# A change to a kernel

A Trainium2 kernel in Tile. Each change is traced through the code before it is run; then its result is given, and at the end why.

## The inputs

From the reference program:

~~~python
D_MODEL = 1024
BATCH = 1
SEQ = 512
DEPTH = 1
GRID_W = 64
HEAD_DIM_A = 128
N_Q_HEADS_A = 8
N_KV_HEADS_A = 2
ROPE_THETA = 10000.0
Q_BLOCK = 128
HEAD_DIM_B = 64
N_HEADS_PER_DIL = 4
DIL_PAIRS = ((128, 1), (512, 4), (2048, 16))
N_HEADS_B = N_HEADS_PER_DIL * len(DIL_PAIRS)
BAND_BLOCK = 64
N_REL_BUCKETS = 32
REL_MAX_DIST = 1024
D_FF = 4 * D_MODEL
D_PLE = 256
NORM_EPS = 1e-6
NEG_INF = -1e30
SPLIT_SIZES = (
    N_Q_HEADS_A * HEAD_DIM_A,
    N_KV_HEADS_A * HEAD_DIM_A,
    N_KV_HEADS_A * HEAD_DIM_A,
    N_HEADS_B * HEAD_DIM_B,
    N_HEADS_B * HEAD_DIM_B,
    N_HEADS_B * HEAD_DIM_B,
    D_MODEL,
    D_MODEL,
)
D_IN_PROJ = sum(SPLIT_SIZES)
MEM_LEN = 256
RET_HEADS = 4
RET_HEAD_DIM = 128
RET_WIDTH = RET_HEADS * RET_HEAD_DIM
DIFF_HEADS = 4
DIFF_HALF_DIM = 64
DIFF_V_DIM = 2 * DIFF_HALF_DIM
DIFF_WIDTH = DIFF_HEADS * DIFF_V_DIM
MIX_WIDTH = RET_WIDTH + DIFF_WIDTH
IN_COLS = 4 * RET_WIDTH + 3 * DIFF_WIDTH
MEM_HEADS = 4
D_FF_2 = 2816
EPS = 1e-6
def setup_inputs(seed=0):
    out = dict(first_inputs(seed))
    for name, value in second_inputs(seed + 1).items():
        if name != "x":
            out[name + "_2"] = value
    return out
def setup_inputs(seed=0):
    import zlib
    import numpy as np
    out = dict(_drawn_inputs(seed))
    spreads = {}
    factors = {'norm_mix_g': 6.079,
     'b_gate': 8.0,
     'q_norm_g': 8.0,
     'k_norm_g': 8.0,
     'norm_ple_g': 7.14,
     'norm_ffn1_2': 5.686,
     'ret_norm_2': 8.0,
     'diff_q_norm_2': 8.0,
     'diff_k_norm_2': 8.0,
     'diff_norm_2': 8.0,
     'norm_mem_q_2': 8.0,
     'norm_mem_kv_2': 8.0,
     'mem_q_norm_2': 8.0,
     'mem_k_norm_2': 8.0,
     'norm_ffn2_2': 8.0,
     'norm_out_2': 2.88}
    for name, (base, spread) in spreads.items():
        noise = np.random.default_rng([zlib.crc32(name.encode()), seed]).standard_normal(out[name].shape)
        drawn = base * np.exp(spread * noise) if base else spread * noise
        out[name] = __import__('jax').numpy.asarray(drawn.astype(out[name].dtype))
    for name, factor in factors.items():
        out[name] = (out[name] * factor).astype(out[name].dtype)
    return out
~~~

## The kernel

This version passes the check below. Parts that the changes do not touch are left out, as marked.

~~~python
import math
from contextlib import ExitStack
import numpy as np
import concourse.bass as bass
import concourse.tile as tile
from concourse import mybir
F32 = mybir.dt.float32
F32R = mybir.dt.float32r
I32 = mybir.dt.int32
AF = mybir.ActivationFunctionType
ALU = mybir.AluOpType
AX = mybir.AxisListType
PSUM = bass.MemoryType.PSUM
DRAM = bass.MemoryType.DRAM
S = 512
D = 1024
P = 128
ML = 256
EPS = 1e-6
NEG = -1e30
MAGIC = float(0x5F3759DF)
LAM_INIT = 0.8 - 0.6 * math.exp(-0.3 * 0)
# ... lines 23 to 30 left out
def t5_bucket(rel):
    nb = 16
    ret = (rel > 0).astype(np.int32) * nb
# ... lines 34 to 40 left out
def constants():
# ... lines 42 to 60 left out
    on = off % 4 == 0
# ... lines 62 to 72 left out
    c["alibi"] = np.ascontiguousarray(al.transpose(1, 0, 2))
# ... lines 74 to 77 left out
    c["decay"] = np.ascontiguousarray(dec.transpose(1, 0, 2).astype(f))
    return c
class Build:
    def __init__(self, tc, ins, out, dbg=None):
        self.tc, self.nc, self.ins, self.out = tc, tc.nc, ins, out
# ... lines 83 to 86 left out
    def pool(self, name, bufs=1, space=None, side=None):
# ... lines 88 to 92 left out
        return self.tc.tile_pool(name=name, bufs=bufs, **kw)
    def chunk(self, name, c0, nc_, k0, nk):
        nc = self.nc
        n = nc_ * nk
        src = self.ins["wts"][self.off:self.off + P * n].rearrange("(p n) -> p n", p=P)
        self.off += P * n
        self.specs.append((name, c0, nc_, k0, nk))
        r = self.wr.tile([P, 1024], F32, tag="wraw", name="wraw")
        nc.sync.dma_start(r[:, :n], src)
        h = self.wh.tile([P, 1024], F32R, tag="whi", name="whi")
        l = self.wh.tile([P, 1024], F32R, tag="wlo", name="wlo")
        nc.scalar.activation(h[:, :n], r[:, :n], AF.Copy)
        nc.vector.tensor_tensor(l[:, :n], r[:, :n], h[:, :n].bitcast(F32), ALU.subtract)
        return (h[:, :n].rearrange("p (k c) -> p k c", k=nk),
                l[:, :n].rearrange("p (k c) -> p k c", k=nk))
    def mm3(self, ps, lh, ll, rh, rl, first, last):
        m = self.nc.tensor.matmul
        m(ps, lh, rh, start=first, stop=False)
        m(ps, lh, rl, start=False, stop=False)
        m(ps, ll, rh, start=False, stop=last)
    def gps(self, n=512):
        t = self.pg.tile([P, 512], F32, tag="g", name="g")
        return t[:, :n] if n != 512 else t
    def sps(self):
        return self.ps.tile([P, 512], F32, tag="s", name="s")
    def aps(self):
        return self.pt.tile([P, 512], F32, tag="a", name="a")
    def weave(self, main, fill, ratio, lead=0.0):
# ... lines 121 to 126 stand in the diff
                    if d is None:
                        break
                    debt -= d
            for _ in fill:
                pass
    def gemmT(self, w, u, ps, k0=0, first=True, last=True, cs=slice(0, 128)):
        h, l = w
        nk = h.shape[1]
        for k in range(nk):
            uh, ul = u[k0 + k]
            self.mm3(ps, h[:, k, cs], l[:, k, cs], uh, ul, first and k == 0, last and k == nk - 1)
    def gemmN(self, w, u, tok, ps, k0, first, last):
        h, l = w
        nk = h.shape[1]
        for k in range(nk):
            uh, ul = u[k0 + k]
            self.mm3(ps, uh[:, tok], ul[:, tok], h[:, k, :], l[:, k, :], first and k == 0, last and k == nk - 1)
    def split(self, src, hi, lo, scale=None):
        nc = self.nc
        if scale is None:
            nc.scalar.activation(hi, src, AF.Copy)
            nc.vector.tensor_tensor(lo, src, hi.bitcast(F32), ALU.subtract)
        else:
            nc.scalar.activation(hi, src, AF.Copy, scale=scale)
            nc.vector.scalar_tensor_tensor(lo, src, scale, hi.bitcast(F32), ALU.mult, ALU.subtract)
    def rsqrt(self, v, n, tag="rs"):
        nc = self.nc
        y = self.sm.tile([P, n], F32, tag=f"{tag}y{n}", name="rsy")
        w = self.sm.tile([P, n], F32, tag=f"{tag}w{n}", name="rsw")
        nc.vector.tensor_scalar(y.bitcast(I32), v.bitcast(I32), -0.5, MAGIC, ALU.mult, ALU.add)
        for _ in range(3):
            nc.vector.scalar_tensor_tensor(w, y, -0.5, y, ALU.mult, ALU.mult)
            nc.vector.tensor_tensor(w, w, v, ALU.mult)
            nc.vector.scalar_tensor_tensor(y, w, 1.5, y, ALU.add, ALU.mult)
        return y
    def small(self, n, tag):
        return self.sm.tile([P, n], F32, tag=f"{tag}{n}", name=tag)
    def transpose(self, out, in_):
        k = in_.shape[0]
        self.nc.tensor.transpose(out, in_, self.ident[:k, :k])
    def squares(self, x, k, acc, scale=None, n=512):
        nc = self.nc
        sq = self.sc.tile([P, 512], F32, tag="sq", name="sq")
        kw = {} if scale is None else {"scale": scale}
        if k == 0:
            nc.scalar.activation(acc[:, :n], x, AF.Square, **kw)
        else:
            nc.scalar.activation(sq[:, :n], x, AF.Square, **kw)
            nc.vector.tensor_tensor(acc[:, :n], acc[:, :n], sq[:, :n], ALU.add)
    def acc_tile(self):
        return self.sc.tile([P, 512], F32, tag="acc", name="acc", bufs=1)
    def stats(self, acc, nb=4):
        nc = self.nc
        ps = self.aps()
        for b in range(nb):
            nc.tensor.matmul(ps[:, b:b + 1], acc[:, b * P:(b + 1) * P], self.ones[:, 0:1], start=True, stop=True)
        v = self.small(nb, "stv")
        nc.vector.tensor_scalar(v, ps[:, :nb], 1.0 / D, EPS, ALU.mult, ALU.add)
        return v
    def bcast(self, col, pool=None, tag="rb"):
        nc = self.nc
        dg = self.sc.tile([P, 4, P], F32, tag="sq", name="dg")
        nc.vector.tensor_tensor(dg, self.ident.unsqueeze(1).to_broadcast([P, 4, P]),
                                col.unsqueeze(2).to_broadcast([P, 4, P]), ALU.mult)
        ps = self.aps()
        nc.tensor.matmul(ps, self.ones, dg.rearrange("p a b -> p (a b)"), start=True, stop=True)
        rb = (pool or self.rbp).tile([P, 512], F32, tag=tag, name=tag)
        nc.scalar.activation(rb, ps, AF.Copy)
        return rb
    def new_u(self, n=512):
        h = self.up.tile([P, 512], F32R, tag="uh", name="uh")
        l = self.up.tile([P, 512], F32R, tag="ul", name="ul")
        return h[:, :n], l[:, :n]
    def norm(self, x, gname, want_b=True, n=512):
        g = self.vec[gname]
        acc = self.acc_tile()
        u = []
        for k in range(8):
            h, l = self.new_u(n)
            self.split(x[k], h, l, scale=g[:, k:k + 1])
            u.append((h, l))
        for k in range(8):
            self.squares(x[k], k, acc, n=n)
        col = self.rsqrt(self.stats(acc, n // P), n // P, "n")
        rb = self.bcast(col) if want_b else None
        return u, col, rb
    def tmp(self, n=512):
        t = self.tp.tile([P, 512], F32, tag="t", name="t")
        return t[:, :n] if n != 512 else t
    def mark(self, name):
        pass
# ... lines 218 to 220 left out
    def run(self):
        tc, nc, es, ins = self.tc, self.nc, self.es, self.ins
# ... lines 223 to 227 left out
        self.sc = es.enter_context(self.pool("sc", bufs=2))
        self.rbp = es.enter_context(self.pool("rb", bufs=1))
        self.tp = es.enter_context(self.pool("tp", bufs=4))
        self.dp = es.enter_context(tc.tile_pool(name="dp", bufs=1, space=DRAM))
        self.pg = es.enter_context(self.pool("pg", bufs=3, space=PSUM))
        self.ps = es.enter_context(self.pool("ps", bufs=3, space=PSUM))
# ... lines 234 to 237 left out
        self.vec = {n: vecs[:, i * 8:(i + 1) * 8] for i, n in enumerate(VEC)}
# ... lines 239 to 251 left out
    def block1(self):
        tc, nc, ins = self.tc, self.nc, self.ins
        L = ExitStack()
        R = ExitStack()
        qk = L.enter_context(self.pool("qk", bufs=12))
        with ExitStack() as X:
            xp = X.enter_context(self.pool("x0", bufs=8, side="right"))
            xs = []
# ... lines 260 to 265 left out
            u, rcol, rb = self.norm(xs, "norm_mix_g")
# ... lines 267 to 293 left out
        qT, kT = [], []
        for part, lst in ((0, qT), (1, kT)):
# ... lines 296 to 309 left out
        for g in range(3):
            ws = [self.chunk("w_in", 1536 + 1536 + g * 256, 256, 4 * j, 4) for j in range(2)]
# ... lines 312 to 330 left out
        def att_b():
            units = [(h, a) for h in range(4) for a in range(4)]
            st = {}
            b12 = {}
            for n in range(len(units) + 2):
                if n < len(units):
# ... lines 337 to 347 left out
                    qs = slice(a * P, (a + 1) * P)
# ... lines 349 to 353 left out
                    sc = bp.tile([P, 768], F32, tag="scb", name="scb")
# ... lines 355 to 359 left out
                if 0 <= n - 2 < len(units):
# ... lines 361 to 364 left out
                    qs = slice(a * P, (a + 1) * P)
                    po = self.aps()
                    hc = slice(h * 64, (h + 1) * 64)
# ... lines 368 to 396 left out
            junk = self.sc.tile([P, 512], F32, tag="sq", name="junk")
# ... lines 398 to 471 left out
        self.weave(att_b(), gemm_a(), 1.25, lead=0.0)
        R.close()
        R = ExitStack()
# ... lines 475 to 496 left out
                    pr = pp.tile([P, S], F32, tag="pr", name="pr", bufs=4)
# ... lines 498 to 513 left out
                        pts[m // 2] = (pp.tile([P, 4, 256], F32R, tag="pth", name="pth"),
                                       pp.tile([P, 4, 256], F32R, tag="ptl", name="ptl"))
# ... lines 516 to 534 left out
        self.weave(att_a(), gemm_gb(), 0.72, lead=1.0)
# ... lines 536 to 538 left out
        M = ExitStack()
        mp = M.enter_context(self.pool("mp", bufs=8, side="right"))
# ... lines 541 to 579 left out
        xs = []
# ... lines 581 to 593 left out
        u, rcol, rb = self.norm(xs, "norm_mlp_g")
# ... lines 595 to 615 left out
        u, rcol, rb = self.norm(xs, "norm_ple_g")
# ... lines 617 to 640 left out
    def open_x(self, side=None, bufs=9):
        self.xes = ExitStack()
        self.xp = self.xes.enter_context(self.pool("x", bufs=bufs, side=side))
    def softmax(self, src, dst, scale=None):
        nc = self.nc
        mx, l = self.small(1, "mx"), self.small(1, "l")
        nc.vector.tensor_reduce(mx, src, AX.X, ALU.max)
        if scale is None:
            nc.vector.tensor_scalar(mx, mx, -1.0, None, ALU.mult)
            nc.scalar.activation(dst, src, AF.Exp, bias=mx, accum_out=l)
        else:
            nc.vector.tensor_scalar(mx, mx, scale, -1.0, ALU.mult, ALU.mult)
            nc.scalar.activation(dst, src, AF.Exp, bias=mx, scale=scale, accum_out=l)
        nc.vector.reciprocal(l, l)
        nc.vector.tensor_scalar(dst, dst, l, None, ALU.mult)
# ... lines 656 to 686 left out
    def block2(self, xs):
        tc, nc, ins = self.tc, self.nc, self.ins
# ... lines 689 to 715 left out
        for k in range(8):
            nc.vector.scalar_tensor_tensor(xs[k], xs[k], gf[:, k:k + 1], rb1, ALU.mult, ALU.mult)
        self.dump("x_b1", xs[0])
        xn = []
        def natural(m, ps):
            t = self.xp.tile([P, S], F32, tag="x", name="x")
            nc.vector.scalar_tensor_tensor(t.rearrange("c (p a) -> c a p", a=4), ps.rearrange("c (a p) -> c a p", a=4), 0.5,
                                           xs[m].rearrange("c (a p) -> c a p", a=4), ALU.mult, ALU.add)
            xn.append(t)
        self.swiglu(xs, u, rb2, "ffn1", natural)
        xs = xn
        self.dump("x_ffn1", xs[0])
        xs = self.hybrid(xs)
        self.dump("x_hyb", xs[0])
        self.memory(xs)
        self.dump("x_mem", xs[0])
        u, rcol, rb = self.norm(xs, "norm_ffn2_2")
        self.swiglu(xs, u, rb, "ffn2", None)
        self.mark("last_norm")
        go = self.vec["norm_out_2"]
        acc = self.acc_tile()
        for k in range(8):
            self.squares(xs[k], k, acc)
        rb = self.bcast(self.rsqrt(self.stats(acc), 4, "n"))
        for k in range(8):
            t = self.tmp()
            nc.vector.scalar_tensor_tensor(t, xs[k], go[:, k:k + 1], rb, ALU.mult, ALU.mult)
            nc.sync.dma_start(self.out[k * P:(k + 1) * P, :], t)
    def hybrid(self, xs):
        tc, nc, ins = self.tc, self.nc, self.ins
        u, rcol, rb = self.norm(xs, "norm_mix_2")
        xscr = self.dp.tile([D, S], F32, name="xscr")
        for k in range(8):
            nc.sync.dma_start(xscr[k * P:(k + 1) * P, :], xs[k])
        self.xes.close()
        L = ExitStack()
        do_p = L.enter_context(self.pool("do"))
        doT = [(do_p.tile([P, S], F32R, name=f"doh{i}"), do_p.tile([P, S], F32R, name=f"dol{i}")) for i in range(4)]
        rv_p = L.enter_context(self.pool("rv"))
        R = ExitStack()
        dp = R.enter_context(self.pool("dp", bufs=2, side="right"))
        lamv = dp.tile([P, 4, 64], F32, tag="lamv", name="lamv", bufs=1)
        nc.scalar.dma_start(lamv, ins["rows"][0:1, 384:640].rearrange("o (a b) -> o a b", a=4).partition_broadcast(P))
        lp = self.small(2, "lp")
        for n in range(2):
            j = self.small(64, "lj")
            nc.vector.tensor_tensor(j, lamv[:, 2 * n, :], lamv[:, 2 * n + 1, :], ALU.mult)
            nc.vector.tensor_reduce(lp[:, n:n + 1], j, AX.X, ALU.add)
        nc.scalar.activation(lp, lp, AF.Exp)
        nlam = do_p.tile([P, 1], F32, name="nlam")
        nc.vector.tensor_tensor(nlam, lp[:, 1:2], lp[:, 0:1], ALU.subtract)
        nc.vector.tensor_scalar(nlam, nlam, -LAM_INIT, None, ALU.add)
        gq = dp.tile([P, 2, 64], F32, tag="dgq", name="dgq", bufs=1)
        nc.scalar.dma_start(gq, ins["rows"][0:1, 256:384].rearrange("o (a b) -> o a b", a=2).partition_broadcast(P))
        gqk = dp.tile([P, 64], F32, tag="gqk", name="gqk", bufs=1)
# ... lines 771 to 776 stand in the diff
        for part, lst in ((0, dqT), (1, dkT)):
            ws = [self.chunk("w_in_2", 2048 + part * 512, 512, 2 * j, 2) for j in range(4)]
            ms = dp.tile([P, 4, 8], F32, tag=f"dms{part}", name=f"dms{part}", bufs=1)
            nat = []
            for a in range(4):
                ps = self.gps()
                for j in range(4):
                    self.gemmN(ws[j], u, slice(a * P, (a + 1) * P), ps, 2 * j, j == 0, j == 3)
# ... lines 785 to 791 stand in the diff
                else:
                    nc.scalar.activation(t, ps, AF.Copy)
                nat.append(t)
# ... lines 795 to 801 stand in the diff
                for a in range(4):
                    n3 = nat[a].rearrange("p (h d) -> p h d", d=64)
                    nc.vector.tensor_tensor(n3, n3, s[:, a].unsqueeze(2).to_broadcast([P, 8, 64]), ALU.mult)
            for i in range(4):
                ps = self.aps()
                for a in range(4):
                    self.transpose(ps[:, a * P:(a + 1) * P], nat[a][:, i * P:(i + 1) * P])
                t = dp.tile([P, S], F32, tag=f"dT{part}", name=f"dT{part}", bufs=4)
                nc.scalar.activation(t, ps, AF.Copy)
                lst.append(t)
        ws = [self.chunk("w_in_2", 3072, 512, 2 * j, 2) for j in range(4)]
        for a in range(4):
            ps = self.gps()
# ... lines 815 to 935 stand in the diff
            ps = self.gps()
            h, l = w
            order = [4, 5, 6, 7, 0, 1, 2, 3]
            for n, k in enumerate(order):
                self.mm3(ps, h[:, k, :], l[:, k, :], allo[k][0], allo[k][1], n == 0, n == 7)
            x0 = self.tmp()
# ... lines 942 to 974 stand in the diff
            nc.vector.tensor_scalar(v, ms.rearrange("p a h -> p (a h)"), 1.0 / 256, EPS, ALU.mult, ALU.add)
            y = self.rsqrt(v, 4, "mk")
            nc.vector.tensor_tensor(y.rearrange("p (a h) -> p a h", a=2), y.rearrange("p (a h) -> p a h", a=2),
                                    mcol.unsqueeze(2).to_broadcast([P, 2, 2]), ALU.mult)
            for a in range(2):
                for h in range(2):
                    tt = nat[a][:, h * 256:(h + 1) * 256]
                    nc.vector.tensor_scalar(tt, tt, y[:, a * 2 + h:a * 2 + h + 1], None, ALU.mult)
            for i in range(4):
                ps = self.aps()
# ... lines 985 to 1064 stand in the diff
    pm = perm()
    a["xT"] = np.ascontiguousarray(np.asarray(inputs["x"])[0][pm].T)
    a["pT"] = np.ascontiguousarray(np.asarray(inputs["p"])[0, 0][pm].T)
    a["memT"] = np.ascontiguousarray(np.asarray(inputs["mem_2"])[0].T)
    cols = [np.asarray(inputs[n]).reshape(-1, P).T for n in VEC + SMALL]
    a["vecs"] = np.ascontiguousarray(np.concatenate(cols, 1))
    a["rows"] = np.ascontiguousarray(np.concatenate([np.asarray(inputs[n]).reshape(1, -1) for n in ROWS], 1))
    a["rel_bias"] = np.ascontiguousarray(np.asarray(inputs["rel_bias"]))
    a.update(constants())
    return a
def pack(inputs, specs):
    w = {}
    out = []
    for name, c0, n, k0, nk in specs:
        if name not in w:
            t = np.asarray(inputs[name])
            w[name] = t[0] if t.ndim == 3 else t
        out.append(w[name][k0 * P:(k0 + nk) * P, c0:c0 + n].reshape(nk, P, n).transpose(1, 0, 2).reshape(-1))
    return np.concatenate(out)
def kernel(**inputs):
    import concourse.bacc as bacc
    from concourse.bass_utils import run_bass_kernel_spmd
    nc = bacc.Bacc("TRN2", target_bir_lowering=False, num_devices=1)
    arrays = host_arrays(inputs)
    ins = {n: nc.dram_tensor(f"in_{n}", v.shape, F32, kind="ExternalInput").ap() for n, v in arrays.items()}
    ins["wts"] = nc.dram_tensor("in_wts", (NW,), F32, kind="ExternalInput").ap()
    out = nc.dram_tensor("out_0_dram", (D, S), F32, kind="ExternalOutput").ap()
    with tile.TileContext(nc) as tc:
        b = Build(tc, ins, out)
# ... lines 1094 to 1098 left out
~~~

## The check

Each version is built for the chip and then run in the instruction-level simulator with its race detector on. The run must end, and the outputs must be finite and agree with the reference within bounds. A version can fail by a data race, a semaphore race, a deadlock, NaN or inf, wrong values, a read of memory that it has not written, or a refusal by the build. The simulator fills memory that was never written with NaN and refuses most reads of bytes that still belong to an earlier tile. Tile gives a tile its slot at its first write; tiles of one tag take their slots in the order in which the code first writes them, while other ready work may be reordered; a deadlock over slots is found when the kernel is built.

## Change 1, to the kernel above

~~~diff
--- before.py
+++ after.py
@@ -121,6 +121,10 @@
         debt = lead
         with self.tc.manual_schedule(engines={mybir.EngineType.PE}):
             for c in main:
+                if callable(c):
+                    while not c():
+                        debt -= next(fill)
+                    continue
                 debt += c * ratio
                 while debt > 0:
                     d = next(fill, None)
@@ -771,6 +775,7 @@
         nc.vector.scalar_tensor_tensor(gqk, gq[:, 0], 0.125, gq[:, 1], ALU.mult, ALU.mult)
         alibi = dp.tile([P, 4, 512], F32, tag="alibi", name="alibi", bufs=1)
         nc.scalar.dma_start(alibi, ins["alibi"])
+        self.mark("dqkv")
         dqT, dkT = [], []
         dv = dp.tile([P, 4, 512], F32, tag="dv", name="dv", bufs=1)
         scales = []
@@ -785,7 +790,7 @@
                 sq = self.sc.tile([P, 512], F32, tag="sq", name="sq")
                 nc.scalar.activation(sq, ps, AF.Square, scale=rcol[:, a:a + 1])
                 nc.vector.tensor_reduce(ms[:, a, :], sq.rearrange("p (h d) -> p h d", d=64), AX.X, ALU.add)
-                t = dp.tile([P, 512], F32, tag="dnat", name="dnat", bufs=4)
+                t = self.tmp()
                 if part == 1:
                     nc.vector.tensor_tensor(t.rearrange("p (h d) -> p h d", d=64), ps.rearrange("p (h d) -> p h d", d=64),
                                             gqk.unsqueeze(1).to_broadcast([P, 8, 64]), ALU.mult)
@@ -795,7 +800,7 @@
             v = self.small(32, "dv")
             nc.vector.tensor_scalar(v, ms.rearrange("p a h -> p (a h)"), 1.0 / 64, EPS, ALU.mult, ALU.add)
             y = self.rsqrt(v, 32, "d")
-            s = dp.tile([P, 4, 8], F32, tag=f"dsc{part}", name=f"dsc{part}", bufs=1)
+            s = dp.tile([P, 4, 8], F32, tag=f"dscl{part}", name=f"dscl{part}", bufs=1)
             nc.vector.tensor_tensor(s, y.rearrange("p (a h) -> p a h", a=4), rcol.unsqueeze(2).to_broadcast([P, 4, 8]), ALU.mult)
             scales.append(s)
             if part == 1:
@@ -815,121 +820,169 @@
             for j in range(4):
                 self.gemmN(ws[j], u, slice(a * P, (a + 1) * P), ps, 2 * j, j == 0, j == 3)
             nc.scalar.activation(dv[:, a, :], ps, AF.Copy, scale=rcol[:, a:a + 1])
-        self.mark("differential_attention")
-        for b in range(4):
-            nk = (b + 1) * P
-            qs = slice(b * P, (b + 1) * P)
-            on = dp.tile([P, 512], F32, tag="don", name="don", bufs=1)
-            om = self.small(4, "dom")
-            for h in range(4):
-                pr = []
-                rl = []
-                for m in range(2):
+        def att_d():
+            units = [(b, h) for b in range(4) for h in range(4)]
+            st, ons, oms, late = {}, {}, {}, {}
+            for n in range(len(units) + 6):
+                if n < len(units):
+                    b, h = units[n]
+                    nk = (b + 1) * P
+                    qs = slice(b * P, nk)
+                    pr, rl = [], []
+                    for m in range(2):
+                        ps = self.sps()
+                        r = slice(64 * m, 64 * m + 64)
+                        nc.tensor.matmul(ps[:, :nk], dqT[h][r, qs], dkT[h][r, :nk], start=True, stop=True)
+                        sc = dp.tile([P, 512], F32, tag="dsc", name="dsc", bufs=5)
+                        nc.vector.scalar_tensor_tensor(sc[:, :nk], ps[:, :nk], scales[0][:, b, 2 * h + m:2 * h + m + 1],
+                                                       alibi[:, h, 512 - nk:], ALU.mult, ALU.add)
+                        mx, l = self.small(1, "mx"), self.small(1, "l")
+                        nc.vector.tensor_reduce(mx, sc[:, :nk], AX.X, ALU.max)
+                        nc.vector.tensor_scalar(mx, mx, -1.0, None, ALU.mult)
+                        nc.scalar.activation(sc[:, :nk], sc[:, :nk], AF.Exp, bias=mx, accum_out=l)
+                        rr = self.small(1, f"rl{m}")
+                        nc.vector.reciprocal(rr, l)
+                        pr.append(sc)
+                        rl.append(rr)
+                    nc.vector.tensor_tensor(rl[1], rl[1], nlam, ALU.mult)
+                    nc.vector.tensor_scalar(pr[0][:, :nk], pr[0][:, :nk], rl[0], None, ALU.mult)
+                    nc.vector.scalar_tensor_tensor(pr[0][:, :nk], pr[1][:, :nk], rl[1], pr[0][:, :nk], ALU.mult, ALU.add)
+                    st[n] = pr[0]
+                    yield 0.43 * (b + 1)
+                if n in late:
+                    b, on = late.pop(n)
                     ps = self.aps()
-                    r = slice(64 * m, 64 * m + 64)
-                    nc.tensor.matmul(ps[:, :nk], dqT[h][r, qs], dkT[h][r, :nk], start=True, stop=True)
-                    sc = dp.tile([P, 512], F32, tag="dsc", name="dsc", bufs=3)
-                    nc.vector.scalar_tensor_tensor(sc[:, :nk], ps[:, :nk], scales[0][:, b, 2 * h + m:2 * h + m + 1],
-                                                   alibi[:, h, 512 - nk:], ALU.mult, ALU.add)
-                    mx, l = self.small(1, "mx"), self.small(1, "l")
-                    nc.vector.tensor_reduce(mx, sc[:, :nk], AX.X, ALU.max)
-                    nc.vector.tensor_scalar(mx, mx, -1.0, None, ALU.mult)
-                    nc.scalar.activation(sc[:, :nk], sc[:, :nk], AF.Exp, bias=mx, accum_out=l)
-                    rr = self.small(1, f"rl{m}")
-                    nc.vector.reciprocal(rr, l)
-                    pr.append(sc)
-                    rl.append(rr)
-                nc.vector.tensor_tensor(rl[1], rl[1], nlam, ALU.mult)
-                nc.vector.tensor_scalar(pr[0][:, :nk], pr[0][:, :nk], rl[0], None, ALU.mult)
-                nc.vector.scalar_tensor_tensor(pr[0][:, :nk], pr[1][:, :nk], rl[1], pr[0][:, :nk], ALU.mult, ALU.add)
-                psT = self.aps()
-                for j in range(b + 1):
-                    self.transpose(psT[:, j * P:(j + 1) * P], pr[0][:, j * P:(j + 1) * P])
-                at = dp.tile([P, 512], F32, tag="dat", name="dat")
-                nc.scalar.activation(at[:, :nk], psT[:, :nk], AF.Copy)
-                po = self.aps()
-                for j in range(b + 1):
-                    nc.tensor.matmul(po[:, :P], at[:, j * P:(j + 1) * P], dv[:, j, h * P:(h + 1) * P],
-                                     start=(j == 0), stop=(j == b))
-                sq = self.sc.tile([P, 512], F32, tag="sq", name="sq")
-                nc.scalar.activation(sq[:, :P], po[:, :P], AF.Square, accum_out=om[:, h:h + 1])
-                nc.vector.tensor_copy(on[:, h * P:(h + 1) * P], po[:, :P])
-            v = self.small(4, "dov")
-            nc.vector.tensor_scalar(v, om, 1.0 / P, EPS, ALU.mult, ALU.add)
-            y = self.rsqrt(v, 4, "do")
-            nc.vector.tensor_scalar(y, y, 1.0 - LAM_INIT, None, ALU.mult)
-            o3 = on.rearrange("p (h d) -> p h d", d=P)
-            nc.vector.tensor_tensor(o3, o3, y.unsqueeze(2).to_broadcast([P, 4, P]), ALU.mult)
-            ps = self.aps()
-            for h in range(4):
-                self.transpose(ps[:, h * P:(h + 1) * P], on[:, h * P:(h + 1) * P])
-            for h in range(4):
-                self.split(ps[:, h * P:(h + 1) * P], doT[h][0][:, qs], doT[h][1][:, qs], scale=self.vec["diff_norm_2"])
-        self.mark("retention_q_k_v")
+                    for h in range(4):
+                        self.transpose(ps[:, h * P:(h + 1) * P], on[:, h * P:(h + 1) * P])
+                    for h in range(4):
+                        qs = slice(b * P, (b + 1) * P)
+                        self.split(ps[:, h * P:(h + 1) * P], doT[h][0][:, qs], doT[h][1][:, qs],
+                                   scale=self.vec["diff_norm_2"])
+                    yield 0.43
+                if 0 <= n - 3 < len(units):
+                    b, h = units[n - 3]
+                    at = st.pop(n - 3)
+                    if h == 0:
+                        ons[b] = dp.tile([P, 512], F32, tag="don", name="don")
+                        oms[b] = self.small(4, "dom")
+                    on, om = ons[b], oms[b]
+                    po = self.aps()
+                    for j in range(b + 1):
+                        nc.tensor.matmul(po[:, :P], at[:, j * P:(j + 1) * P], dv[:, j, h * P:(h + 1) * P],
+                                         start=(j == 0), stop=(j == b))
+                    sq = self.sc.tile([P, 512], F32, tag="sq", name="sq")
+                    nc.scalar.activation(sq[:, :P], po[:, :P], AF.Square, accum_out=om[:, h:h + 1])
+                    nc.vector.tensor_copy(on[:, h * P:(h + 1) * P], po[:, :P])
+                    if h == 3:
+                        v = self.small(4, "dov")
+                        nc.vector.tensor_scalar(v, om, 1.0 / P, EPS, ALU.mult, ALU.add)
+                        y = self.rsqrt(v, 4, "do")
+                        nc.vector.tensor_scalar(y, y, 1.0 - LAM_INIT, None, ALU.mult)
+                        o3 = on.rearrange("p (h d) -> p h d", d=P)
+                        nc.vector.tensor_tensor(o3, o3, y.unsqueeze(2).to_broadcast([P, 4, P]), ALU.mult)
+                        late[n + 2] = (b, on)
+                    yield 0.214 * (b + 1)
+                if 0 <= n - 2 < len(units):
+                    b, h = units[n - 2]
+                    nk = (b + 1) * P
+                    psT = self.aps()
+                    for j in range(b + 1):
+                        self.transpose(psT[:, j * P:(j + 1) * P], st[n - 2][:, j * P:(j + 1) * P])
+                    at = dp.tile([P, 512], F32, tag="dat", name="dat")
+                    nc.scalar.activation(at[:, :nk], psT[:, :nk], AF.Copy)
+                    st[n - 2] = at
+                    yield 0.107 * (b + 1)
         rT = []
-        for i in range(8):
-            w = self.chunk("w_in_2", i * P, P, 0, 8)
-            ps = self.gps()
-            self.gemmT(w, u, ps)
-            t = rv_p.tile([P, S], F32, tag="rT", name="rT", bufs=8)
-            nc.vector.tensor_tensor(t, ps, rb, ALU.mult)
-            rT.append(t)
+        rv = rv_p.tile([P, 4, 512], F32, tag="rv", name="rv", bufs=1)
+        def gemm_r():
+            for i in range(8):
+                w = self.chunk("w_in_2", i * P, P, 0, 8)
+                ps = self.gps()
+                for k in range(8):
+                    self.mm3(ps, w[0][:, k, :], w[1][:, k, :], *u[k], k == 0, k == 7)
+                    yield 0.65
+                t = rv_p.tile([P, S], F32, tag="rT", name="rT", bufs=8)
+                nc.vector.tensor_tensor(t, ps, rb, ALU.mult)
+                rT.append(t)
+            ws = [self.chunk("w_in_2", 1024, 512, 2 * j, 2) for j in range(4)]
+            for a in range(4):
+                ps = self.gps()
+                for j in range(4):
+                    self.gemmN(ws[j], u, slice(a * P, (a + 1) * P), ps, 2 * j, j == 0, j == 3)
+                    yield 1.3
+                nc.scalar.activation(rv[:, a, :], ps, AF.Copy, scale=rcol[:, a:a + 1])
+        self.mark("diff")
+        self.weave(att_d(), gemm_r(), 1.6, lead=0.0)
         R.close()
         R = ExitStack()
-        self.open_x("right", 8)
         rp = R.enter_context(self.pool("rp", bufs=2, side="right"))
-        rv = rp.tile([P, 4, 512], F32, tag="rv", name="rv", bufs=1)
-        ws = [self.chunk("w_in_2", 1024, 512, 2 * j, 2) for j in range(4)]
-        for a in range(4):
-            ps = self.gps()
-            for j in range(4):
-                self.gemmN(ws[j], u, slice(a * P, (a + 1) * P), ps, 2 * j, j == 0, j == 3)
-            nc.scalar.activation(rv[:, a, :], ps, AF.Copy, scale=rcol[:, a:a + 1])
         decay = rp.tile([P, 4, 512], F32, tag="decay", name="decay", bufs=1)
         nc.scalar.dma_start(decay, ins["decay"])
-        nat = [rp.tile([P, 512], F32, tag="rnat", name="rnat", bufs=4) for _ in range(4)]
-        for h in range(4):
-            st = []
-            for m in range(4):
-                ps = self.aps()
-                nq = S - m * P
-                nc.tensor.matmul(ps[:, :nq], rT[4 + h][:, m * P:(m + 1) * P], rT[h][:, m * P:], start=True, stop=True)
-                t = rp.tile([P, 512], F32, tag="st", name="st", bufs=6)
-                nc.vector.tensor_tensor(t[:, m * P:], ps[:, :nq], decay[:, h, :nq], ALU.mult)
-                st.append(t)
-            for n in range(4):
-                po = self.aps()
-                for m in range(n + 1):
-                    nc.tensor.matmul(po[:, :P], st[m][:, n * P:(n + 1) * P], rv[:, m, h * P:(h + 1) * P],
-                                     start=(m == 0), stop=(m == n))
-                bs = self.small(6, "bs")
-                mv = self.small(2, "mv")
-                nc.vector.bn_stats(bs, po[:, :P])
-                nc.vector.bn_aggr(mv, bs)
-                v = self.small(1, "gv")
-                nc.vector.tensor_scalar(v, mv[:, 1:2], EPS, None, ALU.add)
-                y = self.rsqrt(v, 1, "g")
-                nc.vector.tensor_scalar(nat[n][:, h * P:(h + 1) * P], po[:, :P], mv[:, 0:1], y, ALU.subtract, ALU.mult)
+        nat = []
+        def ret():
+            sts = {}
+            for h in range(5):
+                if h < 4:
+                    st = sts[h] = []
+                    for m in range(4):
+                        ps = self.sps()
+                        nq = S - m * P
+                        nc.tensor.matmul(ps[:, :nq], rT[4 + h][:, m * P:(m + 1) * P], rT[h][:, m * P:], start=True, stop=True)
+                        t = rp.tile([P, 512], F32, tag="st", name="st", bufs=8)
+                        nc.vector.tensor_tensor(t[:, m * P:], ps[:, :nq], decay[:, h, :nq], ALU.mult)
+                        st.append(t)
+                        yield 0.214 * (4 - m)
+                if h > 0:
+                    st = sts.pop(h - 1)
+                    hc = slice((h - 1) * P, h * P)
+                    po = self.aps()
+                    for n in range(4):
+                        for m in range(n + 1):
+                            nc.tensor.matmul(po[:, n * P:(n + 1) * P], st[m][:, n * P:(n + 1) * P], rv[:, m, hc],
+                                             start=(m == 0), stop=(m == n))
+                        yield 0.214 * (n + 1)
+                    t = rp.tile([P, 512], F32, tag="rnat", name="rnat", bufs=4)
+                    nc.scalar.activation(t, po, AF.Copy)
+                    mv = self.small(8, "mv")
+                    for n in range(4):
+                        bs = self.small(6, "bs")
+                        nc.vector.bn_stats(bs, t[:, n * P:(n + 1) * P])
+                        nc.vector.bn_aggr(mv[:, 2 * n:2 * n + 2], bs)
+                    v = self.small(4, "gv")
+                    nc.vector.tensor_scalar(v, mv.rearrange("p (n s) -> p n s", s=2)[:, :, 1], EPS, None, ALU.add)
+                    y = self.rsqrt(v, 4, "g")
+                    for n in range(4):
+                        tn = t[:, n * P:(n + 1) * P]
+                        nc.vector.tensor_scalar(tn, tn, mv[:, 2 * n:2 * n + 1], y[:, n:n + 1], ALU.subtract, ALU.mult)
+                    nat.append(t)
         rg = []
-        for i in range(4):
-            w = self.chunk("w_in_2", 1536 + i * P, P, 0, 8)
-            ps = self.gps()
-            self.gemmT(w, u, ps)
-            t = rp.tile([P, S], F32, tag="rg", name="rg", bufs=4)
-            nc.vector.tensor_tensor(t, ps, rb, ALU.mult)
-            nc.scalar.activation(t, t, AF.Silu)
-            rg.append(t)
+        def gemm_rg():
+            for i in range(4):
+                w = self.chunk("w_in_2", 1536 + i * P, P, 0, 8)
+                ps = self.gps()
+                for k in range(8):
+                    self.mm3(ps, w[0][:, k, :], w[1][:, k, :], *u[k], k == 0, k == 7)
+                    yield 0.65
+                t = rp.tile([P, S], F32, tag="rg", name="rg", bufs=4)
+                nc.vector.tensor_tensor(t, ps, rb, ALU.mult)
+                nc.scalar.activation(t, t, AF.Silu)
+                rg.append(t)
+        self.mark("ret")
+        self.weave(ret(), gemm_rg(), 0.9)
         roT = []
         for h in range(4):
             ps = self.aps()
             for n in range(4):
-                self.transpose(ps[:, n * P:(n + 1) * P], nat[n][:, h * P:(h + 1) * P])
+                self.transpose(ps[:, n * P:(n + 1) * P], nat[h][:, n * P:(n + 1) * P])
             t = self.tmp()
             nc.vector.scalar_tensor_tensor(t, ps, self.vec["ret_norm_2"], rg[h], ALU.mult, ALU.mult)
             o = self.new_u()
             self.split(t, *o)
             roT.append(o)
+        R.close()
+        self.open_x("right", 8)
         allo = roT + doT
+        self.mark("wout2")
         xo = []
         for m in range(8):
             w = self.chunk("w_out_2", m * P, P, 0, 8)
@@ -942,33 +995,50 @@
             nc.sync.dma_start(x0, xscr[m * P:(m + 1) * P, :])
             xo.append(self.xp.tile([P, S], F32, tag="x", name="x"))
             nc.vector.tensor_tensor(xo[m], ps, x0, ALU.add)
-        R.close()
         L.close()
         return xo
     def memory(self, xs):
         tc, nc, ins = self.tc, self.nc, self.ins
         L = ExitStack()
         mp = L.enter_context(self.pool("mp2", bufs=1))
-        self.mark("keys_and_values_of_the")
-        um, mcol, _ = self.norm(self.load_mem(mp), "norm_mem_kv_2", want_b=False, n=ML)
+        self.mark("memk")
+        g = self.vec["norm_mem_kv_2"]
+        acc = self.acc_tile()
+        um = []
+        for k in range(8):
+            t = self.tmp(ML)
+            nc.scalar.dma_start(t, ins["memT"][k * P:(k + 1) * P, :])
+            h = mp.tile([P, ML], F32R, name=f"umh{k}")
+            l = mp.tile([P, ML], F32R, name=f"uml{k}")
+            self.split(t, h, l, scale=g[:, k:k + 1])
+            self.squares(t, k, acc, n=ML)
+            um.append((h, l))
+        mcol = mp.tile([P, 2], F32, name="mcol")
+        nc.vector.tensor_copy(mcol, self.rsqrt(self.stats(acc, 2), 2, "n"))
         gk = self.cp.tile([P, 2], F32, name="gqk2")
         nc.vector.scalar_tensor_tensor(gk, self.vec["mem_q_norm_2"], 1.0 / 16, self.vec["mem_k_norm_2"], ALU.mult, ALU.mult)
         kT = [mp.tile([P, ML], F32, name=f"mk{i}") for i in range(8)]
         vh = mp.tile([P, 2, D], F32R, name="mvh")
         vl = mp.tile([P, 2, D], F32R, name="mvl")
+        def natural(w, src, tok, ps, fine):
+            for j in range(4):
+                self.gemmN(w[j], src, tok, ps, 2 * j, j == 0, j == 3)
+                if fine:
+                    yield 1.3
+        def head_sums(ps, col, ms):
+            for h in range(2):
+                sq = self.sc.tile([P, 512], F32, tag="sq", name="sq")
+                nc.scalar.activation(sq[:, :256], ps[:, h * 256:(h + 1) * 256], AF.Square, scale=col, accum_out=ms[:, h:h + 1])
         for c in range(2):
             ws = [self.chunk("mem_w_kv_2", c * 512, 512, 2 * j, 2) for j in range(4)]
             ms = mp.tile([P, 2, 2], F32, name=f"mms{c}")
             nat = []
             for a in range(2):
                 ps = self.gps()
-                for j in range(4):
-                    self.gemmN(ws[j], um, slice(a * P, (a + 1) * P), ps, 2 * j, j == 0, j == 3)
-                for h in range(2):
-                    sq = self.sc.tile([P, 512], F32, tag="sq", name="sq")
-                    nc.scalar.activation(sq[:, :256], ps[:, h * 256:(h + 1) * 256], AF.Square,
-                                         scale=mcol[:, a:a + 1], accum_out=ms[:, a, h:h + 1])
-                t = mp.tile([P, 512], F32, tag="mnat", name="mnat", bufs=4)
+                for _ in natural(ws, um, slice(a * P, (a + 1) * P), ps, False):
+                    pass
+                head_sums(ps, mcol[:, a:a + 1], ms[:, a])
+                t = self.tmp()
                 nc.scalar.activation(t, ps, AF.Copy)
                 nat.append(t)
             v = self.small(4, "mkv")
@@ -985,80 +1055,116 @@
                 for a in range(2):
                     self.transpose(ps[:, a * P:(a + 1) * P], nat[a][:, i * P:(i + 1) * P])
                 nc.scalar.activation(kT[c * 4 + i], ps[:, :ML], AF.Copy, scale=gk[:, i % 2:i % 2 + 1])
-        for c in range(2):
+        self.mark("memq")
+        u, rcol, rb = self.norm(xs, "norm_mem_q_2", want_b=False)
+        oT = [(mp.tile([P, S], F32R, name=f"moh{i}"), mp.tile([P, S], F32R, name=f"mol{i}")) for i in range(4)]
+        scl = {}
+        qTs = {}
+        v_done = set()
+        def gemm_v(c):
             ws = [self.chunk("mem_w_kv_2", D + c * 512, 512, 2 * j, 2) for j in range(4)]
             for a in range(2):
                 ps = self.gps()
-                for j in range(4):
-                    self.gemmN(ws[j], um, slice(a * P, (a + 1) * P), ps, 2 * j, j == 0, j == 3)
+                yield from natural(ws, um, slice(a * P, (a + 1) * P), ps, True)
                 self.split(ps, vh[:, a, c * 512:(c + 1) * 512], vl[:, a, c * 512:(c + 1) * 512], scale=mcol[:, a:a + 1])
-        self.mark("queries")
-        u, rcol, rb = self.norm(xs, "norm_mem_q_2", want_b=False)
-        oT = [(mp.tile([P, S], F32R, name=f"moh{i}"), mp.tile([P, S], F32R, name=f"mol{i}")) for i in range(4)]
-        for c in range(2):
+            v_done.add(c)
+        def gemm_q(c):
             ws = [self.chunk("mem_w_q_2", c * 512, 512, 2 * j, 2) for j in range(4)]
             ms = mp.tile([P, 4, 2], F32, name=f"mqs{c}")
             nat = []
             for a in range(4):
                 ps = self.gps()
-                for j in range(4):
-                    self.gemmN(ws[j], u, slice(a * P, (a + 1) * P), ps, 2 * j, j == 0, j == 3)
-                for h in range(2):
-                    sq = self.sc.tile([P, 512], F32, tag="sq", name="sq")
-                    nc.scalar.activation(sq[:, :256], ps[:, h * 256:(h + 1) * 256], AF.Square,
-                                         scale=rcol[:, a:a + 1], accum_out=ms[:, a, h:h + 1])
-                t = mp.tile([P, 512], F32, tag="mnat", name="mnat", bufs=4)
+                yield from natural(ws, u, slice(a * P, (a + 1) * P), ps, True)
+                head_sums(ps, rcol[:, a:a + 1], ms[:, a])
+                t = self.tmp()
                 nc.scalar.activation(t, ps, AF.Copy)
                 nat.append(t)
             v = self.small(8, "mqv")
             nc.vector.tensor_scalar(v, ms.rearrange("p a h -> p (a h)"), 1.0 / 256, EPS, ALU.mult, ALU.add)
             y = self.rsqrt(v, 8, "mq")
-            s = mp.tile([P, 4, 2], F32, name=f"mqsc{c}")
+            s = scl[c] = mp.tile([P, 4, 2], F32, name=f"mqsc{c}")
             nc.vector.tensor_tensor(s, y.rearrange("p (a h) -> p a h", a=4), rcol.unsqueeze(2).to_broadcast([P, 4, 2]), ALU.mult)
-            qT = []
+            qTs[c] = []
             for i in range(4):
                 ps = self.aps()
                 for a in range(4):
                     self.transpose(ps[:, a * P:(a + 1) * P], nat[a][:, i * P:(i + 1) * P])
                 t = mp.tile([P, S], F32, tag="mqT", name="mqT", bufs=4)
                 nc.scalar.activation(t, ps, AF.Copy)
-                qT.append(t)
-            if c == 1:
-                oT += [self.new_u() for _ in range(4)]
-            for hh in range(2):
-                h = c * 2 + hh
-                pth = mp.tile([P, 2, S], F32R, tag="mpth", name="mpth", bufs=1)
-                ptl = mp.tile([P, 2, S], F32R, tag="mptl", name="mptl", bufs=1)
-                for b in range(4):
+                qTs[c].append(t)
+                yield 0.43
+        def att_m(c):
+            units = [(hh, b) for hh in range(2) for b in range(4)]
+            st, pts, due = {}, {}, {}
+            for n in range(len(units) + 4):
+                if n < len(units):
+                    hh, b = units[n]
+                    h = c * 2 + hh
                     qs = slice(b * P, (b + 1) * P)
-                    ps = self.aps()
+                    ps = self.sps()
                     for i in range(2):
-                        nc.tensor.matmul(ps[:, :ML], qT[hh * 2 + i][:, qs], kT[h * 2 + i], start=(i == 0), stop=(i == 1))
+                        nc.tensor.matmul(ps[:, :ML], qTs[c][hh * 2 + i][:, qs], kT[h * 2 + i], start=(i == 0), stop=(i == 1))
                     pr = mp.tile([P, ML], F32, tag="mpr", name="mpr", bufs=3)
-                    self.softmax(ps[:, :ML], pr, scale=s[:, b, hh:hh + 1])
+                    self.softmax(ps[:, :ML], pr, scale=scl[c][:, b, hh:hh + 1])
+                    st[n] = pr
+                    yield 0.43
+                if n in due:
+                    yield lambda: c in v_done
+                    hh = due.pop(n)
+                    h = c * 2 + hh
+                    pth, ptl = pts.pop(hh)
+                    for i in range(2):
+                        po = self.aps()
+                        vc = slice(h * 256 + i * P, h * 256 + (i + 1) * P)
+                        for j in range(2):
+                            self.mm3(po, vh[:, j, vc], vl[:, j, vc], pth[:, j, :], ptl[:, j, :], j == 0, j == 1)
+                        self.split(po, *oT[h * 2 + i])
+                        yield 1.3
+                if 0 <= n - 2 < len(units):
+                    hh, b = units[n - 2]
+                    if b == 0:
+                        pts[hh] = (mp.tile([P, 2, S], F32R, tag="mpth", name="mpth", bufs=1),
+                                   mp.tile([P, 2, S], F32R, tag="mptl", name="mptl", bufs=1))
+                    pth, ptl = pts[hh]
+                    pr = st.pop(n - 2)
                     psT = self.aps()
                     for j in range(2):
                         self.transpose(psT[:, j * P:(j + 1) * P], pr[:, j * P:(j + 1) * P])
+                    qs = slice(b * P, (b + 1) * P)
                     self.split(psT[:, :ML].rearrange("k (j q) -> k j q", j=2), pth[:, :, qs], ptl[:, :, qs])
-                for i in range(2):
-                    po = self.aps()
-                    vc = slice(h * 256 + i * P, h * 256 + (i + 1) * P)
-                    for j in range(2):
-                        self.mm3(po, vh[:, j, vc], vl[:, j, vc], pth[:, j, :], ptl[:, j, :], j == 0, j == 1)
-                    self.split(po, *oT[h * 2 + i])
+                    if b == 3:
+                        due[n + 1] = hh
+                    yield 0.21
+        def chain(*gs):
+            for g_ in gs:
+                yield from g_
+        pend = []
+        def gemm_o():
+            for m in range(3):
+                w = self.chunk("mem_w_o_2", m * P, P, 0, 8)
+                ps = self.gps()
+                for k in range(4):
+                    self.mm3(ps, w[0][:, k, :], w[1][:, k, :], *oT[k], k == 0, False)
+                    yield 0.65
+                pend.append((w, ps))
+        for _ in gemm_q(0):
+            pass
+        self.mark("matt0")
+        self.weave(att_m(0), chain(gemm_v(0), gemm_q(1)), 1.6, lead=7.0)
+        self.mark("matt1")
+        oT += [self.new_u() for _ in range(4)]
+        self.weave(att_m(1), chain(gemm_v(1), gemm_o()), 0.8, lead=5.0)
+        self.mark("memo")
         for m in range(8):
-            w = self.chunk("mem_w_o_2", m * P, P, 0, 8)
-            ps = self.gps()
-            self.gemmT(w, oT, ps)
+            if m < 3:
+                w, ps = pend[m]
+            else:
+                w = self.chunk("mem_w_o_2", m * P, P, 0, 8)
+                ps = self.gps()
+            for k in range(4 if m < 3 else 0, 8):
+                self.mm3(ps, w[0][:, k, :], w[1][:, k, :], *oT[k], k == 0, k == 7)
             nc.vector.tensor_tensor(xs[m], xs[m], ps, ALU.add)
         L.close()
-    def load_mem(self, pool):
-        ts = []
-        for k in range(8):
-            t = pool.tile([P, ML], F32, tag="memx", name="memx", bufs=2)
-            self.nc.scalar.dma_start(t, self.ins["memT"][k * P:(k + 1) * P, :])
-            ts.append(t)
-        return ts
 NW = 44302336
 def host_arrays(inputs):
     a = {}
~~~

### Trace

1. The hunks in order.
 - `weave`: an item of `main` may be a callable, and `fill` is then advanced until it returns true.
 - Hybrid q/k: `dnat` tiles become `self.tmp()` (tag `t`, 4 slots), and `dsc{part}` becomes `dscl{part}`.
 - Differential attention becomes `att_d` (tags `dsc` 5, `don` 2, `dat` 2, `sps`, `aps`), woven with `gemm_r` (`gps`, `rT` 8, `rv` moved to `rv_p`).
 - Retention becomes `ret` (`st` 8, `rnat` 4, one `po` bank per head) with `gemm_rg`. `nat` is indexed by head, and `open_x` follows `R.close()`.
 - Memory: inputs stream through `t` into `umh/uml`, and `mcol` is copied. `gemm_v`, `gemm_q`, `att_m` and `gemm_o` are woven, and `pend` holds three `gps` banks. `load_mem` is removed.

2. Does the `t` ring of four suffice for q/k? Each part writes nat[0..3], four tiles, with no other `tmp()` in between. The transposes of `nat[a]` follow, so part 1's first write waits only on work that does not need part 1. Closed. `dsc0` and `dsc` were distinct tags already, so the rename is harmless.

3. `att_d` indices, over n = 0..21. At n=2 `st[0]` becomes `at`. At n=3 `at = st.pop(0)` takes it. At n=9, unit 9 scores, unit 6 is multiplied and unit 7 is transposed. At n=17 `st[15]` becomes `at`, and n=18 consumes it. `late[n + 2]` for b=3 is set at n=18 and read at n=20, below 22. No item is lost.

4. Slots in `att_d`. At unit n the live `dsc` tiles are pr[0] of n-2 and n-1 plus two new ones: 4 of 5. Were the slots a strict ring, tile 2n+1 would wait on tile 2n-4, pr[0] of n-2, whose transposes come later in iteration n. Does that close a cycle? Those transposes need `st[n-2]`, which is finished, and an `aps` bank, whose readers do not depend on the new `dsc` tile. With free slots taken at first write there is no fixed wait on tile 2n-4.
 - `don` of b is first written at n=4b+3 and last read at 4b+8. b+1 starts at 4b+7 and b+2 at 4b+11, so two slots hold.
 - `dat` is written at n and read at n+1, ahead of the next write.

5. `gemm_r` shares only PE order with `att_d`: it uses `gps`, weight tiles and `rv_p`. Its `gps` banks are emptied by `tensor_tensor(t, ps, rb...)` or the scaled Copy, neither of which needs `att_d`. All eight `rT` and `rv` are traced before `weave` returns, because `for _ in fill` drains. `rcol` carries tag `ny4` while the new rsqrts use `doy4`, so they take none of its slots.

6. Retention. Four groups now share one `po` bank. Does `start=(m == 0)` of group n damage earlier ones? The Trainium skill's PSUM page says the first-matmul flag clears bits over the bank and quadrants, not data. A fault needs an earlier group still open. Loop n finishes `stop=(m == n)` before n+1 starts, and PE is under `manual_schedule`. Fills between them write `pg` banks. Closed by the loop nesting.

7. Readers in `ret`. `st[m]` is written from column m*P and read at block n>=m, so no unwritten bytes are read. `st` has 8 slots: four of h and four of h-1, the latter consumed in the same iteration h, before h+1. `mv` of 8 columns is fully written by four `bn_aggr`, and the view `[:, :, 1]` gives four variances matching `v`. `nat[h]` block n holds queries of block n by head dim, and the transpose `nat[h][:, n * P:(n + 1) * P]` gives the former layout. `rg` and `rnat` are read before `R.close()`, and x tiles are opened after.

8. Memory K. Each `t` gets a DMA, then `split` and `squares`, within trip k. For its slot the fifth load waits only on the readers of an earlier `t` tile. `h`, `l` have names `umh0`..`uml7`, each live to `gemm_v(1)`. Distinct names in a one-buffer pool are how `mk{i}` and `moh{i}` stay live together. `mcol` has its own tile.

9. The risky weave: `att_m(0)` against `gemm_q(1)`, since `mqT` has only 4 slots and qTs[0] is still being read. If the transposes i=2,3 entered PE order before scores of unit 7, their two `aps` banks would be stuck waiting for `mqT` while `att_m` needed `aps`. Numbers: lead 7, ratio 1.6. Before unit 7's scores main has cost 7*0.43 + 5*0.21 + 2.6 = 6.66, so debt is 17.7, or 18.3 after them. Steps of 1.3 give 15 fill steps, and 24 steps (8 of v, 16 of q) precede the first transpose. Main's whole cost is 3.44+1.68+5.2 = 10.32, total 23.5, below 31.2. The transposes therefore fall in the final drain, after every read of qTs[0]. No cycle.

10. Gate `yield lambda: c in v_done`. For c=0, at n=6 the debt is 7+3.85*1.6 = 13.2, so 11 steps are done. The ninth already passed `v_done.add(0)`. For c=1 the debt is 5+3.85*0.8 = 8.1, so 7 steps are done. The gate pulls the eighth, then the ninth, which runs the split, adds c and stops in `gemm_o`. `next(fill)` does not exhaust. V is thus written in trace order before `vh` is read.

11. `mpth` has one buffer. Unit 3 is transposed at n=5, due at 6. In iteration 6 the multiply comes before unit 4 allocates the new pair. For hh=1, due is 10, within range(12). `mpr` has 3 slots: n, n-1, n-2 live, with n-2 released in iteration n.

12. `gemm_o` uses oT[0..3], finished in the first weave. `pend` holds three `gps` banks, and `gemm_v(1)` comes first and releases its own. `att_m(1)` takes no `gps`. The finish loop starts at k=4 with start False, and no other matmul targets those banks in between. m=3 waits for the add of m=0. The four `new_u` pairs of oT are written after the last read of `u` in the drained `gemm_q(1)`.

13. Weights: the chunk set is the same (8+4+8+4+4+8 in hybrid; 8+8+8+8 in memory), so `NW` holds. `chunk` appends specs in trace order. The lines that hand specs to `pack` are left out.

14. Space. Memory pool grows 16 KiB for um, less 8 for `mnat` and 2 for `memx`: about 75 KiB plus 16 of x, 91. Hybrid peaks near 92 KiB of its own tiles, against 92 before in retention. Some of the fixed pools are left out, so the total cannot be formed. Growth is a few KiB.

15. Weighing. No fault follows from the printed lines. The riskiest new access is the `mqT` write of `gemm_q(1)` over qTs[0], closed by the 24 fill steps ahead of its transposes against 15 reached by unit 7. Remaining doubt lies in unseen buffer counts and space. The forecast is that it passes.

Verdict before the run: it passes the check (chance of passing: 83 in 100).

### Result

The version passed the check.

## Why change 1 passed

A near version read memory that it had not written, or went out of bounds:

~~~text
RuntimeError: Attempt to read data for sbuf tensor mvh_12309 (id: 1891) accessed memory that's potentially conflicting with
  - rT_11103 (line 900, 
~~~

From that version to this one:

~~~diff
--- before.py
+++ after.py
@@ -122,4 +122,8 @@
         with self.tc.manual_schedule(engines={mybir.EngineType.PE}):
             for c in main:
+                if callable(c):
+                    while not c():
+                        debt -= next(fill)
+                    continue
                 debt += c * ratio
                 while debt > 0:
@@ -1057,4 +1061,5 @@
         scl = {}
         qTs = {}
+        v_done = set()
         def gemm_v(c):
             ws = [self.chunk("mem_w_kv_2", D + c * 512, 512, 2 * j, 2) for j in range(4)]
@@ -1063,4 +1068,5 @@
                 yield from natural(ws, um, slice(a * P, (a + 1) * P), ps, True)
                 self.split(ps, vh[:, a, c * 512:(c + 1) * 512], vl[:, a, c * 512:(c + 1) * 512], scale=mcol[:, a:a + 1])
+            v_done.add(c)
         def gemm_q(c):
             ws = [self.chunk("mem_w_q_2", c * 512, 512, 2 * j, 2) for j in range(4)]
@@ -1104,4 +1110,5 @@
                     yield 0.43
                 if n in due:
+                    yield lambda: c in v_done
                     hh = due.pop(n)
                     h = c * 2 + hh
~~~

The place closest to breaking is the read of V in `att_m(1)`. Its `mm3(po, vh[:, j, vc], ...)` is traced from one generator, while the writes come from the other, `gemm_v(1)`.

With lead 5.0 and ratio 0.8, main has yielded 7*0.43 + 4*0.21 = 3.85 when `n` is 6. The debt has then received 5 + 3.08 = 8.08, which buys seven fill steps of 1.3. The fifth step runs the split for `a` = 0. The split for `a` = 1 runs only on the ninth. Without a gate, `j` = 1 would read `vh[:, 1, vc]`, with `vc` inside columns 512 to 767, before anything wrote it.

The near version lacks the callable branch, `v_done` and the gate. Its message names a read of `mvh` that conflicts with `rT`, a tile of the closed hybrid pool. That fits bytes of `mvh` not yet written. The message does not print the slice. The added lines change the order only for `c` = 1, where the one write to `vh` that they move ahead of the read is the split for `a` = 1, so the diff points to `vh[:, 1]`.

Here `yield lambda: c in v_done` makes `weave` run `debt -= next(fill)` until `v_done.add(c)`, which stands after both splits. For `c` = 0 eleven steps have already run, so the gate is idle.

The deciding rule comes from the code and the stated check: a tile's write must be traced before its read. Tile adds semaphores for the order in which the code is traced and does not move a later write ahead of the read.

On a chip. No chip run of this version is shown, and a pass in the simulator leaves that open.

The trace in hindsight. The forecast was right. Step 10 decided it: 13.2 and 8.1 of debt, eleven and seven steps, and the ninth step as the one that adds `c` all recount. Step 15 is false where it says "The riskiest new access is the `mqT` write". That write has a margin of 15 steps against 24. V in the second weave stands at 7 against a needed 9, is saved only by the gate, and is what broke the near version. The other counts hold, including step 9's 6.66 and 10.32, and step 14's 75 and 92 KiB. The pass settles the doubts about space and unseen buffer counts in steps 14 and 15, and the spec order of step 13, which rested on left-out lines.

To carry over. When two generators are interleaved by a cost ratio and one reads what the other writes, count the fill steps traced before the first read against the step that runs the last write, and look for a gate that forces the difference.
